# A change to a kernel

A Trainium2 kernel in raw Bass for eight cores. Each change is traced through the code before it is run; then its result is given, and at the end why.

## The inputs

From the reference program:

~~~python
D_MODEL = 2048
BATCH = 2
SEQ = 8192
DEPTH = 1
CHUNK = 128
A_HEADS = 8
A_WIDTH = D_MODEL
A_HEAD_DIM = A_WIDTH // A_HEADS
B_WIDTH = D_MODEL
CONV_WIDTH = 3
N_BRANCH = 2
DN_ALPHA = (2.0 * DEPTH) ** 0.25
DN_BETA = (8.0 * DEPTH) ** -0.25
LN_EPS = 1e-5
IN_WIDTHS = (A_WIDTH, A_WIDTH, A_WIDTH, B_WIDTH, B_WIDTH, B_WIDTH, B_WIDTH, D_MODEL, D_MODEL)
IN_COLS = 3 * A_WIDTH + 4 * B_WIDTH + N_BRANCH * D_MODEL
def setup_inputs(seed: int = 0) -> dict:
    key = jax.random.key(seed)
    ks = jax.random.split(key, 16)
    nrm = jax.random.normal
    x = nrm(ks[0], (BATCH, SEQ, D_MODEL), jnp.float32)
    w_in = nrm(ks[1], (DEPTH, D_MODEL, IN_COLS), jnp.float32) * D_MODEL ** -0.5
    b_gate = 0.02 * nrm(ks[2], (DEPTH, N_BRANCH * D_MODEL), jnp.float32)
    ln_v_g = 1.0 + 0.02 * nrm(ks[3], (DEPTH, A_WIDTH), jnp.float32)
    ln_v_b = 0.02 * nrm(ks[4], (DEPTH, A_WIDTH), jnp.float32)
    w_s = nrm(ks[5], (DEPTH, A_HEADS, CHUNK, CHUNK), jnp.float32) * (0.5 * CHUNK ** -0.5)
    b_s = 1.0 + 0.02 * nrm(ks[6], (DEPTH, A_HEADS, CHUNK), jnp.float32)
    conv_w = nrm(ks[7], (DEPTH, CONV_WIDTH, B_WIDTH), jnp.float32) * CONV_WIDTH ** -0.5
    conv_b = 0.02 * nrm(ks[8], (DEPTH, B_WIDTH), jnp.float32)
    w_oa = nrm(ks[9], (DEPTH, A_WIDTH, D_MODEL), jnp.float32) * (A_WIDTH ** -0.5 * DN_BETA)
    w_ob = nrm(ks[10], (DEPTH, B_WIDTH, D_MODEL), jnp.float32) * (B_WIDTH ** -0.5 * DN_BETA)
    w_out = nrm(ks[11], (DEPTH, D_MODEL, D_MODEL), jnp.float32) * (D_MODEL ** -0.5 * DN_BETA)
    ln_g = 1.0 + 0.02 * nrm(ks[12], (DEPTH, D_MODEL), jnp.float32)
    ln_b = 0.02 * nrm(ks[13], (DEPTH, D_MODEL), jnp.float32)
    return {"x": x, "w_in": w_in, "b_gate": b_gate, "ln_v_g": ln_v_g, "ln_v_b": ln_v_b,
            "w_s": w_s, "b_s": b_s, "conv_w": conv_w, "conv_b": conv_b,
            "w_oa": w_oa, "w_ob": w_ob, "w_out": w_out, "ln_g": ln_g, "ln_b": ln_b}
~~~

## The kernel

This version passes the check below. Parts that the changes do not touch are left out, as marked.

~~~python
import numpy as np
import concourse.bass as bass
import concourse.mybir as mybir
from concourse.bass_utils import run_bass_kernel_spmd
F32 = mybir.dt.float32
BF16 = mybir.dt.bfloat16
U8 = mybir.dt.uint8
ALU = mybir.AluOpType
AF = mybir.ActivationFunctionType
N_CORES = 8
D = 2048
KC = D // 128
SEQ = 8192
TOK = 2048
HALO = 2
LN_EPS = 1e-5
DN_ALPHA = 2.0 ** 0.25
NV = 8
NSLAB = 8 + 64 + 32
NQ = 160
NCH = TOK // 128
TILES = ((1, 1), (1, 0), (0, 1), (0, 0))
def q_u(h, tp): return 4 * h + 2 * tp
def q_z(h, tp): return 4 * h + 2 * tp + 1
def q_b(j, m, tp): return 32 + 8 * j + 2 * m + tp
def q_g(s, tp): return 96 + 2 * s + tp if s < 13 else 122 + 3 * tp + s - 13
def q_o(tp, pr, b, r): return 128 + 16 * tp + 4 * pr + 2 * b + r
def w_uz(h, m): return NV + 2 * h + m
def w_b(j, m): return NV + 16 + 4 * j + m
def w_g(s): return NV + 48 + s
def w_o(q): return NV + 64 + q - 128
SLAB_OF = [0] * NQ
SIDE_OF = [0] * NQ
for _tp in range(2):
    for _h in range(8):
        for _m in range(2):
            SLAB_OF[q_u(_h, _tp) + _m] = w_uz(_h, _m)
            SIDE_OF[q_u(_h, _tp) + _m] = _tp
    for _j in range(8):
        for _m in range(4):
            SLAB_OF[q_b(_j, _m, _tp)] = w_b(_j, _m)
            SIDE_OF[q_b(_j, _m, _tp)] = _tp
    for _s in range(16):
        SLAB_OF[q_g(_s, _tp)] = w_g(_s)
        SIDE_OF[q_g(_s, _tp)] = _tp
    for _q in range(128 + 16 * _tp, 144 + 16 * _tp):
        SLAB_OF[_q] = w_o(_q)
        SIDE_OF[_q] = (_q // 2) % 2
FIRST_Q = {w: SLAB_OF.index(w) for w in range(NV, NSLAB)}
LAST_Q = {w: NQ - 1 - SLAB_OF[::-1].index(w) for w in range(NV, NSLAB)}
V_ITEMS = [[(0, 0), (0, 1), (1, 0), (1, 1), (0, 2), (0, 3), (1, 2), (1, 3)]] + [[divmod(i, 4) for i in range(8)]] * 15
def v_head(g, hh): return 2 * (g // 4) + hh
def v_done(h): return 8 * (4 * (h // 2) + 3) + (8 if h % 2 else 4)
def mx_tiles(h, tp): return [4 * (4 * (h // 2) + 2 * tp + t) + 2 * (h % 2) + dh for t in range(2) for dh in range(2)]
LOAD_AT = {w: LAST_Q[w - 3] + 1 if w - 3 >= NV else 0 for w in range(NV + 2, NSLAB)}
SUMS_AT = {w: LAST_Q[w - 2] + 1 if w - 2 >= NV else 0 for w in range(NV + 1, NSLAB)}
W_OWN = w_g(15)
SUMS_AT[W_OWN] = FIRST_Q[W_OWN] - 1
def sums_of(w): return 2 if w == W_OWN else w % 2
DG = [(c, n) for p in range(2) for c in range(4) for n in (2 * p, 2 * p + 1)]
DG += [(c, n) for c in range(4, NCH) for n in range(4)]
NXY = 6
def build_program():
    nc = bass.Bass("TRN2", target_bir_lowering=False)
    xT_d = nc.dram_tensor("xT", [16, 128, 2048], F32, kind="ExternalInput").ap()
    xh_d = nc.dram_tensor("xh", [128, 32], F32, kind="ExternalInput").ap()
    xtok_d = nc.dram_tensor("xtok", [TOK, D], F32, kind="ExternalInput").ap()
    w_v_d = nc.dram_tensor("w_v", [8, 128, 4096], F32, kind="ExternalInput").ap()
    w_q_d = nc.dram_tensor("w_q", [64, 128, 4096], F32, kind="ExternalInput").ap()
    w_o_d = nc.dram_tensor("w_o", [16, 128, 4096], F32, kind="ExternalInput").ap()
    w_out_d = nc.dram_tensor("w_out", [4, 128, 8192], F32, kind="ExternalInput").ap()
    wsT_d = nc.dram_tensor("wsT", [128, 8 * 128], F32, kind="ExternalInput").ap()
    bs_t = nc.dram_tensor("bs", [8, 128], F32, kind="ExternalInput")
    pp_d = nc.dram_tensor("pp", [128, 128], F32, kind="ExternalInput").ap()
    lng_t = nc.dram_tensor("lng", [1, D], F32, kind="ExternalInput")
    lnb_t = nc.dram_tensor("lnb", [1, D], F32, kind="ExternalInput")
    out_d = nc.dram_tensor("out", [TOK, D], F32, kind="ExternalOutput").ap()
    mx_d = nc.dram_tensor("mx_s", [16, 128, 4, 512], F32).ap()
    y_d = nc.dram_tensor("y_s", [4, 128, 7, 8, 512], BF16).ap()
    g_d = nc.dram_tensor("g_s", [32, 128, 4, 512], F32).ap()
    wo_s = nc.dram_tensor("wo_s", [16, 128, 4096], BF16).ap()
    wf_s = nc.dram_tensor("wf_s", [4, 128, 8192], BF16).ap()
    mg_d = nc.dram_tensor("mg_s", [4, 128, 16, 512], BF16).ap()
    XB = 57344
    RAW_O = 2 * XB
    R2_O = RAW_O + 3 * 8192
    T_O = R2_O + 32768
    PP_O = T_O + 36864
    ST_O = PP_O + 576
    XH_O = ST_O + 2048
    ARENA = XH_O + 64
    assert ARENA <= 212000, ARENA
    arena = nc.alloc_sbuf_tensor("arena", [128, ARENA], U8)
    ps = nc.alloc_psum_tensor("ps", [128, 8, 512], F32)
    def view(off, nbytes, dt, pattern=None, **kw):
        v = arena[:, off:off + nbytes].bitcast(dt)
        if pattern is not None:
            v = v.rearrange(pattern, **kw)
        return v
    XR = [[view(s * XB + b * 8192, 8192, BF16, "p (k t) -> p k t", k=8) for b in range(7)] for s in range(2)]
    XRX = [[view(s * XB + b * 8192, 8192, BF16, "p (h k t) -> p k h t", h=2, k=8) for b in range(7)] for s in range(2)]
    XRF = [[view(s * XB + b * 8192, 8192, BF16) for b in range(7)] for s in range(2)]
    XTRA = [[view(R2_O + s * 16384 + b * 8192, 8192, BF16) for b in range(2)] for s in range(2)]
    def xplain(tp, par, j):
        if par == j:
            return XRF[tp][par]
        return XTRA[tp][0] if par == 0 else XTRA[tp][1]
    RAW = [view(RAW_O + i * 8192, 8192, BF16) for i in range(3)]
    SUMS_O = (R2_O, R2_O + 10240, T_O + 26624)
    SUMS = [view(o, 10240, BF16, "p (s k c) -> p s k c", s=5, k=8) for o in SUMS_O]
    SUMF = [view(o, 10240, BF16, "p (s f) -> p s f", s=5) for o in SUMS_O]
    S2 = [view(R2_O + 20480 + i * 2048, 2048, F32) for i in range(2)]
    TE = view(R2_O + 24576, 2048, F32)
    GB = view(R2_O + 26624, 2048, F32)
    GV = [view(T_O + i * 1024, 1024, F32) for i in range(12)]
    VH = [view(T_O + 12288 + i * 512, 512, BF16) for i in range(16)]
    CC = view(T_O + 20480, 8192, F32, "p (k t) -> p k t", k=16)
    WSB = view(T_O + 28672, 2048, BF16, "p (h t) -> p h t", h=8)
    MX = [view(T_O + 30720 + i * 2048, 2048, F32) for i in range(3)]
    MXB = view(T_O, 8192, F32, "p (s t) -> p s t", s=4)
    UB = view(T_O + 12288, 8192, F32, "p (s t) -> p s t", s=4)
    YS = view(T_O + 20512, 9216, BF16, "p (s t) -> p s t", s=9)
    SZ = [view(T_O + 30720 + i * 2048, 2048, F32) for i in range(2)]
    HB = [view(T_O + i * 8200, 8200, F32) for i in range(2)]
    TMP = view(T_O + 16400, 4096, F32)
    HBH = view(T_O, 16400, F32, "p (c t) -> p c t", c=2)[:, :, 0:2]
    GT = [view(T_O + i * 8192, 8192, F32, "p (s t) -> p s t", s=4) for i in range(2)]
    OG = [[view(T_O + (1 - b) * 16384 + r * 8192, 8192, F32, "p (s t) -> p s t", s=4) for r in range(2)] for b in range(2)]
    MGT = [view(o, 4096, BF16, "p (c t f) -> p c t f", c=2, t=2) for o in (T_O + 32768, R2_O + 28672)]
    WO = [view((n // 2) * XB + (n % 2) * 16384, 16384, BF16, "p (k n) -> p k n", k=KC) for n in range(4)]
    WOF = [view((n // 2) * XB + (n % 2) * 16384, 16384, BF16) for n in range(4)]
    MGS = [view(s * XB + 32768, 16384, BF16, "p (k t) -> p k t", k=KC) for s in range(2)]
    XY = [view(RAW_O + i * 8192, 8192, F32) for i in (2, 0, 3, 1, 4, 5)]
    LNG = view(T_O, 8192, F32)
    LNB = view(T_O + 8192, 8192, F32)
    PP = view(PP_O, 512, F32)
    STAT = view(ST_O, 2048, F32)
    XHS = STAT[:, 160:164]
    XHALO = view(XH_O, 64, BF16, "p (k t) -> p k t", k=KC)
    S_WSF = view(16384, 4096, F32, "p (h t) -> p h t", h=8)
    S_WSF2 = view(16384, 4096, F32)
    S_BS = view(20480, 4096, F32, "p (h t) -> p h t", h=8)
    S_ONE = view(24576, 512, F32)
    NHALF = STAT[:, 128:136]
    EPS_AP = STAT[:, 144:145]
    def pp_lnvg(dc): return PP[:, dc:dc + 1]
    def pp_lnvb(dc): return PP[:, 16 + dc:16 + dc + 1]
    def pp_convw(k, g): return PP[:, 32 + k * 16 + g:32 + k * 16 + g + 1]
    def pp_convb(g): return PP[:, 80 + g:80 + g + 1]
    def pp_bgate(i): return PP[:, 96 + i:96 + i + 1]
    def mv_of(g): return STAT[:, 32 + (g % 2) * 16:48 + (g % 2) * 16].rearrange("p (c t) -> p c t", c=8)
    def rs_of(g): return STAT[:, 64 + (g % 2) * 16:72 + (g % 2) * 16]
    def ve_of(g): return STAT[:, 96 + (g % 2) * 16:104 + (g % 2) * 16]
    def last_blocks(): return [XY[(NCH - 1) % NXY][:, n * 512:(n + 1) * 512] for n in range(4)]
    def d_base(c): return 192 + (c % 6) * 48
    def b21(q): return ps[:, 4 * (q % 2), :]
    def b12(q): return ps[:, 4 * (q % 2) + 1, :]
    def b11(q): return ps[:, 4 * (q % 2) + 2, :]
    def b22(q): return ps[:, 4 * (q % 2) + 3, :]
    def bank(q, k): return (b22, b21, b12, b11)[k](q)
    def plain(w, i, j): return RAW[w % 3].rearrange("p (j i k c) -> p j i k c", j=2, i=2, k=8)[:, j, i]
    def plainf(w, i, j): return RAW[w % 3].rearrange("p (j i f) -> p j i f", j=2, i=2)[:, j, i]
    s_wc = nc.alloc_semaphore("s_wc")
    s_set = nc.alloc_semaphore("s_set")
    s_setp = nc.alloc_semaphore("s_setp")
    s_ones = nc.alloc_semaphore("s_ones")
    s_tri = nc.alloc_semaphore("s_tri")
    s_pp = nc.alloc_semaphore("s_pp")
    s_wsd = nc.alloc_semaphore("s_wsd")
    s_bsd = nc.alloc_semaphore("s_bsd")
    s_xh = nc.alloc_semaphore("s_xh")
    s_x = [nc.alloc_semaphore("s_x%d" % i) for i in range(8)]
    s_raw = [nc.alloc_semaphore("s_raw%d" % i) for i in range(3)]
    s_v = nc.alloc_semaphore("s_v")
    s_gv = nc.alloc_semaphore("s_gv")
    s_dv = nc.alloc_semaphore("s_dv")
    s_rs = nc.alloc_semaphore("s_rs")
    s_mp = nc.alloc_semaphore("s_mp")
    s_mx = nc.alloc_semaphore("s_mx")
    s_mxs = [nc.alloc_semaphore("s_mxs%d" % i) for i in range(3)]
    s_xs = nc.alloc_semaphore("s_xs")
    s_ws = nc.alloc_semaphore("s_ws")
    s_q = nc.alloc_semaphore("s_q")
    s_st = nc.alloc_semaphore("s_st")
    s_s2 = nc.alloc_semaphore("s_s2")
    s_con = nc.alloc_semaphore("s_con")
    s_mxl = nc.alloc_semaphore("s_mxl")
    s_um = nc.alloc_semaphore("s_um")
    s_y = nc.alloc_semaphore("s_y")
    s_yn = nc.alloc_semaphore("s_yn")
    s_ys = nc.alloc_semaphore("s_ys")
    s_hp = nc.alloc_semaphore("s_hp")
    s_ha = nc.alloc_semaphore("s_ha")
    s_hd = nc.alloc_semaphore("s_hd")
    s_tm = nc.alloc_semaphore("s_tm")
    s_cv = nc.alloc_semaphore("s_cv")
    s_gs = [nc.alloc_semaphore("s_gs%d" % i) for i in range(2)]
    s_yb = [[nc.alloc_semaphore("s_yb%d_%d" % (s, b)) for b in range(7)] for s in range(2)]
    s_og = [[[nc.alloc_semaphore("s_og%d_%d_%d" % (b, r, k)) for k in range(4)] for r in range(2)] for b in range(2)]
    s_mg = nc.alloc_semaphore("s_mg")
    s_ms = [[nc.alloc_semaphore("s_ms%d_%d" % (r, t)) for t in range(2)] for r in range(2)]
    s_wo = [nc.alloc_semaphore("s_wo%d" % i) for i in range(4)]
    s_ml = [nc.alloc_semaphore("s_ml%d" % i) for i in range(2)]
    s_ln = nc.alloc_semaphore("s_ln")
    s_xy = [nc.alloc_semaphore("s_xy%d" % i) for i in range(NXY)]
    s_d = nc.alloc_semaphore("s_d")
    s_res = nc.alloc_semaphore("s_res")
    s_bn = nc.alloc_semaphore("s_bn")
    s_ag = nc.alloc_semaphore("s_ag")
    s_sd = nc.alloc_semaphore("s_sd")
    s_rc = nc.alloc_semaphore("s_rc")
    s_nm = nc.alloc_semaphore("s_nm")
    s_lg = nc.alloc_semaphore("s_lg")
    s_lz = nc.alloc_semaphore("s_lz")
    s_lb = nc.alloc_semaphore("s_lb")
    s_out = [nc.alloc_semaphore("s_out%d" % i) for i in range(NXY)]
    def dv_st(g, c): return 25 * g + 2 * c + 1
    def dv_mv(g, c): return 25 * g + 2 * c + 2
    def dv_ve(g): return 25 * g + 17
    def dv_vh(g, c): return 25 * g + 18 + c
    def y_uz(h, tp): return 2 * h + tp
    def y_b(j, tp): return 16 + 2 * j + tp
    def run_pe(e):
        def raw(w):
            e.wait_ge(s_raw[w % 3], 16 * (w // 3 + 1))
        def product(out, lhs, rhs, more=False):
            for k in range(8):
                m = e.matmul(out, lhs[:, k], rhs[:, k], start=(k == 0 and not more), stop=(k == 7), skip_group_check=more)
            m.then_inc(s_q, 1)
        def v_group(g):
            tp, t = divmod(g % 4, 2)
            for i, (hh, c) in enumerate(V_ITEMS[g]):
                n = 8 * g + i
                h = v_head(g, hh)
                wv = RAW[h % 3].rearrange("p (k c) -> p k c", k=KC)
                if c == 0:
                    raw(h)
                if g < 4 and hh == 0 and c % 2 == 0:
                    e.wait_ge(s_x[2 * g + c // 2], 32)
                if n >= 4:
                    e.wait_ge(s_gv, n - 3)
                for k in range(KC):
                    xk = xplain(tp, k % 2, t).rearrange("p (h k t) -> p h k t", h=2, k=8)
                    m = e.matmul(ps[:, n % 4, 0:256], xk[:, c // 2, k // 2, (c % 2) * 128:(c % 2 + 1) * 128], wv[:, k, :],
                                 start=(k == 0), stop=(k == KC - 1))
                m.then_inc(s_v, 1)
        def mix(g):
            for i in range(4):
# ... lines 249 to 251 left out
                if g > 0:
                    e.wait_ge(s_mx, 4 * (g - 1) + i + 1)
                else:
                    e.wait_ge(s_set, 18)
                for c4 in range(4):
# ... lines 257 to 259 left out
        def halo_rows(q, w):
            for i in range(2):
                for k in range(KC):
                    m = e.matmul(b22(q)[:, 2 * i:2 * i + 2], plain(w, i, k % 2)[:, k // 2, :], XHALO[:, k, :], start=(k == 0), stop=(k == KC - 1))
            m.then_inc(s_hp, 1)
        def quad(q):
            w, s = SLAB_OF[q], SIDE_OF[q]
            j, ph = divmod(q - 32, 8)
            first_halo = 32 <= q < 96 and ph == 0
            second_halo = 32 <= q < 96 and ph == 2
            ysrc = 16 * ((q - 128) // 16 + 1) if q >= 128 else 0
            mov = XR[s] if q >= 128 else XRX[s]
            raw(w)
            e.wait_ge(s_ws, 5 * (w - NV) + 1)
            if q == 0:
                e.wait_ge(s_xs, 10)
            if first_halo or second_halo:
                if j == 0 and first_halo:
                    e.wait_ge(s_xh, 16)
                e.wait_ge(s_con, 4 * (q - 2) + 1)
                halo_rows(q, w)
            if q >= 2:
                e.wait_ge(s_con, 4 * (q - 2) + 2)
            else:
                e.wait_ge(s_gv, 125) if q == 0 else e.wait_ge(s_mx, 61)
            if ysrc:
                e.wait_ge(s_yb[s][0], ysrc)
            product(b21(q), SUMS[sums_of(w)][:, 1], mov[0])
            if q >= 2:
                e.wait_ge(s_con, 4 * (q - 2) + 3)
            else:
                e.wait_ge(s_gv, 126) if q == 0 else e.wait_ge(s_mx, 62)
            if ysrc:
                e.wait_ge(s_yb[s][3], ysrc)
            product(b12(q), plain(w, 0, 0), mov[3])
            if q >= 2:
                e.wait_ge(s_con, 4 * (q - 2) + 4)
            else:
                e.wait_ge(s_gv, 127) if q == 0 else e.wait_ge(s_mx, 63)
            if ysrc:
                e.wait_ge(s_yb[s][2], ysrc)
            e.wait_ge(s_ws, 5 * (w - NV) + 2)
            product(b11(q), SUMS[sums_of(w)][:, 0], mov[2])
            if q < 2:
                e.wait_ge(s_gv, 128) if q == 0 else e.wait_ge(s_mx, 64)
            if first_halo:
                e.wait_ge(s_ha, j + 1)
# ... lines 307 to 336 left out
        for q in range(1, NQ):
            quad(q)
        for dg, (c, n) in enumerate(DG):
            tb = c // 4
            if c == 0 or (c % 4 == 0 and n == 0):
                e.wait_ge(s_ml[tb % 2], 16 * (tb // 2 + 1))
                if c == 0:
                    e.wait_ge(s_wo[n], 16)
            if dg < 8:
                e.wait_ge(s_con, 4 * (159 if dg < 4 else 160))
            else:
                e.wait_ge(s_res, dg - 7)
            for k in range(KC):
# ... lines 350 to 352 left out
    def run_act(e):
        def second(q):
            e.wait_ge(s_q, 7 * q + 1)
            if q >= 2:
                e.wait_ge(s_st, 6 * (q - 2) + 1)
            e.activation(out=S2[q % 2], in_=b21(q), func=AF.Copy).then_inc(s_s2, 1)
        def tile_done(q, k):
            e.wait_ge(s_st, 6 * q + (3, 4, 5, 6)[k])
        def store_mg(u, r, t):
            tp, pr = divmod(u, 4)
            ee = 2 * pr + r
            e.wait_ge(s_mg, 4 * (2 * u + r) + (3 if t else 4))
            e.dma_start(out=mg_d[tp * 2 + t][:, 2 * ee:2 * ee + 2, :], in_=MGT[r][:, :, t, :]).then_inc(s_ms[r][t], 16)
        def last_tap(j, tp, c):
            cv = 2 * (2 * j + tp) + 1 - c
            e.wait_ge(s_con, 4 * q_b(j, 1, tp) + (2 if c else 4))
            e.wait_ge(s_cv, 2 * cv)
            e.activation(out=TMP, in_=HB[c][:, 2 + tp * 1024:1026 + tp * 1024], func=AF.Identity,
                         bias=pp_convb(2 * j + c), scale=pp_convw(2, 2 * j + c)).then_inc(s_tm, 1)
# ... lines 372 to 376 left out
        for h in range(8):
            for tp in range(2):
                n = y_uz(h, tp)
                q = q_u(h, tp)
                second(q)
                for k, (c, t) in enumerate(TILES):
                    tile_done(q, k)
                    if n > 0:
                        e.wait_ge(s_y, 4 * (n - 1) + k + 1)
                    else:
                        e.wait_ge(s_mp, 64)
                    e.activation(out=UB[:, 2 * c + t, :], in_=bank(q, k), func=AF.Gelu_apprx_tanh).then_inc(s_con, 1)
                q = q_z(h, tp)
                second(q)
                for k in range(4):
                    tile_done(q, k)
                    if 4 * n + k >= 2:
                        e.wait_ge(s_y, 4 * n + k - 1)
                    else:
                        for i in range(3):
                            e.wait_ge(s_mxs[i], 16 * len(range(i, 64, 3)))
                    e.activation(out=SZ[k % 2], in_=bank(q, k), func=AF.Silu).then_inc(s_con, 1)
        for j in range(8):
            for tp in range(2):
# ... lines 401 to 405 left out
                second(q)
                for k, (c, t) in enumerate(TILES):
                    tile_done(q, k)
                    e.wait_ge(s_y, 4 * y_b(j, 0))
# ... lines 410 to 423 left out
                second(q)
                for k in range(4):
                    tile_done(q, k)
                    e.wait_ge(s_y, 4 * n + k - 1)
                    e.activation(out=SZ[k % 2], in_=bank(q, k), func=AF.Silu).then_inc(s_con, 1)
        for q in range(96, 128):
            s = SLAB_OF[q] - w_g(0)
            i = q - 96
            second(q)
            for k, (c, t) in enumerate(TILES):
                tile_done(q, k)
                if k == 0:
                    e.wait_ge(s_y, 128)
                    e.wait_ge(s_gs[i % 2], 16 * (i // 2))
                e.activation(out=GT[i % 2][:, 2 * c + t, :], in_=bank(q, k), func=AF.Sigmoid,
                             bias=pp_bgate((s % 2) * 16 + (s // 2) * 2 + c)).then_inc(s_con, 1)
        for q in range(128, NQ):
            second(q)
            if q > 130 and (q - 1) // 2 % 2:
                u, r = (q - 129) // 4, (q - 1) % 2
                for t in (1, 0):
                    store_mg(u, r, t)
        for t in (1, 0):
            store_mg(7, 1, t)
        for c in range(NCH):
            so = d_base(c)
            e.wait_ge(s_ag, c + 1)
            if c >= 6:
                e.wait_ge(s_rc, 2 * (c - 6) + 1)
            e.activation(out=STAT[:, so + 28:so + 29], in_=STAT[:, so + 25:so + 26], func=AF.Sqrt, bias=EPS_AP).then_inc(s_sd, 1)
            e.wait_ge(s_rc, 2 * c + 2)
            for blk in [XY[c % NXY]] if c < NCH - 1 else last_blocks():
                e.activation(out=blk, in_=blk, func=AF.Identity, bias=STAT[:, so + 31:so + 32],
                             scale=STAT[:, so + 30:so + 31]).then_inc(s_nm, 1)
        for n in (1, 3):
            e.wait_ge(s_lz, n + 1)
            e.dma_start(out=out_d[(NCH - 1) * 128:, n * 512:(n + 1) * 512], in_=last_blocks()[n]).then_inc(s_out[(NCH - 1) % NXY], 16)
    def run_dve(e):
        def xsum(tp, b):
            i, j, op = {2: ((0, 0), (1, 1), ALU.add), 3: ((0, 1), (1, 1), ALU.subtract), 4: ((1, 0), (0, 0), ALU.subtract),
                        5: ((0, 0), (0, 1), ALU.add), 6: ((1, 0), (1, 1), ALU.add)}[b]
            for t in range(4):
                e.wait_ge(s_x[tp * 4 + t], 32)
            e.tensor_tensor(out=XRF[tp][b], in0=xplain(tp, *i), in1=xplain(tp, *j), op=op).then_inc(s_xs, 1)
        def wsum(w, i):
            k, (ai, aj), (bi, bj), op, used = ((1, (1, 0), (1, 1), ALU.add, 1), (0, (0, 0), (1, 1), ALU.add, 3),
                                               (3, (1, 0), (0, 0), ALU.subtract, 4), (2, (0, 0), (0, 1), ALU.add, 6),
                                               (4, (0, 1), (1, 1), ALU.subtract, 7))[i]
            if i == 0:
                e.wait_ge(s_raw[w % 3], 16 * (w // 3 + 1))
            if w == NV:
                e.wait_ge(s_v, 8 * 14)
            elif w == NV + 1:
                e.wait_ge(s_v, 128)
            elif w == W_OWN:
                e.wait_ge(s_ys, 16 * 32)
            else:
                e.wait_ge(s_q, 7 * LAST_Q[w - 2] + used)
            e.tensor_tensor(out=SUMF[sums_of(w)][:, k], in0=plainf(w, ai, aj), in1=plainf(w, bi, bj), op=op).then_inc(s_ws, 1)
        def begin(q):
            for w in range(NV + 1, NSLAB):
                if SUMS_AT[w] == q:
                    for i in range(5):
                        wsum(w, i)
        def t32(q):
            e.wait_ge(s_s2, q + 1)
            e.wait_ge(s_q, 7 * q + 2)
            e.tensor_tensor(out=TE, in0=b12(q), in1=S2[q % 2], op=ALU.subtract).then_inc(s_st, 1)
        def t321(q):
            e.wait_ge(s_st, 6 * q + 1)
            e.wait_ge(s_q, 7 * q + 3)
            e.tensor_tensor(out=TE, in0=TE, in1=b11(q), op=ALU.add).then_inc(s_st, 1)
        def d22(q):
            e.wait_ge(s_st, 6 * q + 2)
            e.wait_ge(s_q, 7 * q + 4)
            e.tensor_tensor(out=b22(q), in0=TE, in1=b22(q), op=ALU.add).then_inc(s_st, 1)
        def c22(q):
            t32(q)
            t321(q)
            d22(q)
        def g21(q):
            e.wait_ge(s_q, 7 * q + 5)
            e.tensor_tensor(out=GB, in0=TE, in1=b21(q), op=ALU.add).then_inc(s_st, 1)
        def g12(q):
            e.wait_ge(s_st, 6 * q + 4)
            e.wait_ge(s_q, 7 * q + 6)
            e.tensor_tensor(out=GB, in0=GB, in1=b12(q), op=ALU.subtract).then_inc(s_st, 1)
        def c11(q):
            e.wait_ge(s_st, 6 * q + 5)
            e.wait_ge(s_q, 7 * q + 7)
            e.tensor_tensor(out=b11(q), in0=GB, in1=b11(q), op=ALU.add).then_inc(s_st, 1)
        def mix_out(g, tiles):
            for i in tiles:
                n = 4 * g + i
                dc = 2 * v_head(g, i // 2) + i % 2
                e.wait_ge(s_mp, n + 1)
                if n >= 3:
                    e.wait_ge(s_mxs[n % 3], 16 * (n // 3))
                e.scalar_tensor_tensor(out=MX[n % 3].rearrange("p (c t) -> p c t", c=4),
                                       in0=ps[:, 4 + i, :].rearrange("p (c t) -> p c t", c=4), scalar=pp_lnvg(dc),
                                       in1=CC[:, dc, :].unsqueeze(1).broadcast_to([128, 4, 128]),
                                       op0=ALU.mult, op1=ALU.add).then_inc(s_mx, 1)
        def y_slot(k): return (1, 8, 7, 0)[k]
        def y_tile(n, k, qz, a):
            e.wait_ge(s_con, 4 * qz + k + 1)
            if k == 0 and n > 0:
                e.wait_ge(s_ys, 16 * n)
            e.tensor_tensor(out=YS[:, y_slot(k), :], in0=a, in1=SZ[k % 2], op=ALU.mult).then_inc(s_y, 1)
        def y_sums(n):
            e.wait_ge(s_y, 4 * n + 4)
            e.tensor_tensor(out=YS[:, 2, :], in0=YS[:, 0, :], in1=YS[:, 1, :], op=ALU.add).then_inc(s_yn, 1)
            e.tensor_tensor(out=YS[:, 3, :], in0=YS[:, 7, :], in1=YS[:, 1, :], op=ALU.subtract).then_inc(s_yn, 1)
            e.tensor_tensor(out=YS[:, 4, :], in0=YS[:, 8, :], in1=YS[:, 0, :], op=ALU.subtract).then_inc(s_yn, 1)
            e.tensor_tensor(out=YS[:, 5, :], in0=YS[:, 0, :], in1=YS[:, 7, :], op=ALU.add).then_inc(s_yn, 1)
            e.tensor_tensor(out=YS[:, 6, :], in0=YS[:, 8, :], in1=YS[:, 1, :], op=ALU.add).then_inc(s_yn, 1)
        def conv_of(j, tp, c): return 2 * (2 * j + tp) + 1 - c
        def conv1(j, tp, c):
            cv, o = conv_of(j, tp, c), tp * 1024
            e.wait_ge(s_tm, cv + 1)
            if tp == 0:
                e.wait_ge(s_hd, j + 1)
            e.scalar_tensor_tensor(out=TMP, in0=HB[c][:, o + 1:o + 1025], scalar=pp_convw(1, 2 * j + c), in1=TMP,
                                   op0=ALU.mult, op1=ALU.add).then_inc(s_cv, 1)
        def conv0(j, tp, c):
            cv, o = conv_of(j, tp, c), tp * 1024
            e.wait_ge(s_cv, 2 * cv + 1)
            e.scalar_tensor_tensor(out=HB[c][:, o:o + 1024], in0=HB[c][:, o:o + 1024], scalar=pp_convw(0, 2 * j + c), in1=TMP,
                                   op0=ALU.mult, op1=ALU.add).then_inc(s_cv, 1)
        e.memset(S_ONE, 1.0).then_inc(s_ones, 1)
        e.memset(NHALF, -0.5)
        e.memset(EPS_AP, LN_EPS).then_inc(s_set, 1)
        for g in range(16):
            MV, RS, VE = mv_of(g), rs_of(g), ve_of(g)
            for c in range(8):
                n = 8 * g + c
                st6 = STAT[:, (c % 2) * 16:(c % 2) * 16 + 6]
                e.wait_ge(s_gv, n + 1)
                e.bn_stats(out=st6, in_=GV[n % 12]).then_inc(s_dv, 1)
                e.wait_ge(s_dv, dv_st(g, c))
                e.bn_aggr(out=MV[:, c, :], in_=st6).then_inc(s_dv, 1)
            e.wait_ge(s_dv, dv_mv(g, 7))
            e.tensor_scalar(out=VE, in0=MV[:, :, 1], scalar1=LN_EPS, scalar2=None, op0=ALU.add).then_inc(s_dv, 1)
            if g > 0:
                mix_out(g - 1, (0, 1, 2))
            e.wait_ge(s_rs, g + 1)
            if g >= 2:
                e.wait_ge(s_mp, 4 * (g - 1))
            for c, (hh, c4) in enumerate(V_ITEMS[g]):
                e.tensor_scalar(out=VH[(g % 2) * 8 + hh * 4 + c4], in0=GV[(8 * g + c) % 12], scalar1=MV[:, c, 0:1], scalar2=RS[:, c:c + 1],
                                op0=ALU.subtract, op1=ALU.mult).then_inc(s_dv, 1)
            if g > 0:
                mix_out(g - 1, (3,))
            if g == 0:
# ... lines 577 to 581 left out
                for dc in range(16):
                    h = dc // 2
                    e.scalar_tensor_tensor(out=CC[:, dc, :], in0=ps[:, 4 + h // 4, (h % 4) * 128:(h % 4 + 1) * 128], scalar=pp_lnvb(dc),
                                           in1=S_BS[:, h, :], op0=ALU.mult, op1=ALU.add).then_inc(s_set, 1)
                e.wait_ge(s_set, 18)
            if 3 <= g <= 12:
# ... lines 588 to 591 left out
        for h in range(8):
            for tp in range(2):
# ... lines 594 to 610 left out
                g21(q)
                for k, (c, t) in enumerate(TILES):
                    e.wait_ge(s_um, 4 * n + k + 1)
                    y_tile(n, k, q, UB[:, 2 * c + t, :])
                    if k == 0:
                        g12(q)
                    elif k == 1:
                        c11(q)
                y_sums(n)
        def h_tile(j, tp, k):
            c, t = TILES[k]
            q = q_b(j, 1, tp)
            hb = HB[c][:, 2 + tp * 1024 + t * 512:514 + tp * 1024 + t * 512]
            if k == 0:
                e.wait_ge(s_con, 4 * q_b(j, 0, tp) + 4)
            e.wait_ge(s_st, 6 * q + 3 + k)
            e.tensor_tensor(out=hb, in0=hb, in1=bank(q, k), op=ALU.mult).then_inc(s_con, 1)
        def bb_tile(j, tp, k):
            c, t = TILES[k]
            q = q_b(j, 2, tp)
            cvt = HB[c][:, tp * 1024 + t * 512:512 + tp * 1024 + t * 512]
            e.wait_ge(s_st, 6 * q + 3 + k)
            e.wait_ge(s_cv, 4 * (2 * j + tp) + (2 if c else 4))
            e.tensor_tensor(out=cvt, in0=cvt, in1=bank(q, k), op=ALU.mult).then_inc(s_con, 1)
        def yb_tile(j, tp, k):
            c, t = TILES[k]
            e.wait_ge(s_con, 4 * q_b(j, 2, tp) + k + 1)
            y_tile(y_b(j, tp), k, q_b(j, 3, tp), HB[c][:, tp * 1024 + t * 512:512 + tp * 1024 + t * 512])
        for j in range(8):
# ... lines 640 to 661 left out
            e.tensor_tensor(out=HBH, in0=XHS.rearrange("p (c t) -> p c t", c=2),
                            in1=b22(q)[:, 0:4].rearrange("p (c t) -> p c t", c=2), op=ALU.mult).then_inc(s_hd, 1)
            t32(q)
            t321(q)
# ... lines 666 to 748 left out
        for q in range(128, NQ):
            u, b, r = (q - 128) // 4, (q // 2) % 2, q % 2
            begin(q)
            c22(q)
            for k, (c, t) in enumerate(TILES):
                if k == 1:
                    g21(q)
                elif k == 2:
                    g12(q)
                elif k == 3:
                    c11(q)
                e.wait_ge(s_st, 6 * q + 3 + k)
                e.wait_ge(s_og[b][r][k], 16 * (u + 1))
                og = OG[b][r][:, 2 * c + t, :]
                e.tensor_tensor(out=og, in0=og, in1=bank(q, k), op=ALU.mult).then_inc(s_con, 1)
        def scale_shift(c):
            so = d_base(c)
            e.wait_ge(s_sd, c + 1)
            e.reciprocal(out=STAT[:, so + 30:so + 31], in_=STAT[:, so + 28:so + 29]).then_inc(s_rc, 1)
            e.wait_ge(s_rc, 2 * c + 1)
            e.scalar_tensor_tensor(out=STAT[:, so + 31:so + 32], in0=STAT[:, so + 24:so + 25], scalar=-1.0,
                                   in1=STAT[:, so + 30:so + 31], op0=ALU.mult, op1=ALU.mult).then_inc(s_rc, 1)
        def gain(c):
            if c == 0:
                e.wait_ge(s_ln, 32)
            e.wait_ge(s_nm, c + 1)
            e.tensor_tensor(out=XY[c % NXY], in0=XY[c % NXY], in1=LNG, op=ALU.mult).then_inc(s_lg, 1)
        closed = []
        for dg, (c, n) in enumerate(DG):
            so = d_base(c)
            blk = XY[c % NXY][:, n * 512:(n + 1) * 512]
            e.wait_ge(s_xy[c % NXY], 16 * (c // NXY + 1))
            e.wait_ge(s_d, dg + 1)
            e.scalar_tensor_tensor(out=blk, in0=blk, scalar=float(DN_ALPHA), in1=ps[:, dg % 8, :], op0=ALU.mult,
                                   op1=ALU.add).then_inc(s_res, 1)
            e.wait_ge(s_res, dg + 1)
            if c >= 6 and n == 0:
                e.wait_ge(s_nm, c - 5)
            e.bn_stats(out=STAT[:, so + n * 6:so + (n + 1) * 6], in_=blk).then_inc(s_bn, 1)
            if closed and n in (0, 2) and closed[-1][1] == 0:
                scale_shift(closed[-1][0])
                closed[-1][1] = 1
            elif closed and n in (1, 3) and closed[-1][1] == 1:
                gain(closed[-1][0])
                closed[-1][1] = 2
            if n == 3:
                e.wait_ge(s_bn, dg + 1)
                e.bn_aggr(out=STAT[:, so + 24:so + 26], in_=STAT[:, so:so + 24]).then_inc(s_ag, 1)
                closed.append([c, 0])
        scale_shift(NCH - 1)
        for n, blk in enumerate(last_blocks()):
            e.wait_ge(s_nm, NCH + n)
            e.tensor_tensor(out=blk, in0=blk, in1=LNG[:, n * 512:(n + 1) * 512], op=ALU.mult).then_inc(s_lg, 1)
            e.wait_ge(s_lg, NCH + n)
            e.tensor_tensor(out=blk, in0=blk, in1=LNB[:, n * 512:(n + 1) * 512], op=ALU.add).then_inc(s_lz, 1)
    def run_pool(e):
        def load_slab(w):
            if w == NV + 64:
                e.wait_ge(s_wc, 16 * 24)
            src = w_v_d[w] if w < NV else w_q_d[w - NV] if w < NV + 64 else wo_s[(w - NV - 64) % 16]
            e.dma_start(out=RAW[w % 3], in_=src).then_inc(s_raw[w % 3], 16)
        def load_x(tp, j, half):
            for par in range(2):
                dst = xplain(tp, par, j)[:, half * 2048:(half + 1) * 2048]
                src = xT_d[((tp * 2 + j) * 2 + half) * 2 + par]
                e.dma_start(out=dst, in_=src).then_inc(s_x[tp * 4 + j * 2 + half], 16)
        def begin(q):
            for w in range(NV + 2, NSLAB):
                if LOAD_AT[w] == q:
                    if w == NV + 2:
                        e.wait_ge(s_v, 128)
                    else:
                        e.wait_ge(s_q, 7 * (LAST_Q[w - 3] + 1))
                    load_slab(w)
        load_slab(0)
        load_x(0, 0, 0)
        load_slab(1)
        load_x(0, 0, 1)
        load_x(0, 1, 0)
        load_x(0, 1, 1)
        load_x(1, 0, 0)
        load_x(1, 0, 1)
        load_x(1, 1, 0)
        load_x(1, 1, 1)
        load_slab(2)
        e.dma_start(out=XHALO, in_=xh_d.rearrange("p (k t) -> p k t", k=KC)).then_inc(s_xh, 16)
# ... lines 835 to 844 left out
        for h in range(8):
            for tp in range(2):
# ... lines 847 to 849 left out
                e.wait_ge(s_mxl, 16 * (n + 1))
                for k, (c, t) in enumerate(TILES):
                    u = UB[:, 2 * c + t, :]
                    e.wait_ge(s_con, 4 * q + k + 1)
                    e.tensor_tensor(out=u, in0=u, in1=MXB[:, 2 * c + t, :], op=ALU.mult).then_inc(s_um, 1)
                begin(q + 1)
        for q in range(32, 128):
            begin(q)
            if 34 <= q < 82 and q % 2 == 0:
                i = (q - 34) // 2
                e.wait_ge(s_q, 7 * q)
                if i < 16:
                    e.dma_start(out=wo_s[i], in_=w_o_d[i]).then_inc(s_wc, 16)
                else:
                    n, half = divmod(i - 16, 2)
                    e.dma_start(out=wf_s[n][:, half * 4096:(half + 1) * 4096],
                                in_=w_out_d[n][:, half * 4096:(half + 1) * 4096]).then_inc(s_wc, 16)
        for q in range(128, NQ):
            u, b, r = (q - 128) // 4, (q // 2) % 2, q % 2
            begin(q)
            if q == 158:
                e.wait_ge(s_q, 7 * 158)
                for n in range(2):
                    e.dma_start(out=WOF[n], in_=wf_s[n]).then_inc(s_wo[n], 16)
            if b == 1:
                for k, (c, t) in enumerate(TILES):
                    e.wait_ge(s_con, 4 * q + k + 1)
                    if k < 2 and u > 0:
                        e.wait_ge(s_ms[r][t], 16 * u)
                    e.tensor_tensor(out=MGT[r][:, c, t, :], in0=OG[0][r][:, 2 * c + t, :], in1=OG[1][r][:, 2 * c + t, :],
                                    op=ALU.add).then_inc(s_mg, 1)
        e.wait_ge(s_q, 7 * NQ)
        for n in range(2, 4):
            e.dma_start(out=WOF[n], in_=wf_s[n]).then_inc(s_wo[n], 16)
        e.wait_ge(s_ln, 32)
        for c in range(NCH - 1):
            e.wait_ge(s_lg, c + 1)
            e.tensor_tensor(out=XY[c % NXY], in0=XY[c % NXY], in1=LNB, op=ALU.add).then_inc(s_lb, 1)
    def run_sp(e):
        e.dma_start(out=PP, in_=pp_d).then_inc(s_pp, 16)
        e.wait_ge(s_x[0], 32)
        e.dma_start(out=S_WSF, in_=wsT_d.rearrange("p (h t) -> p h t", h=8)).then_inc(s_wsd, 16)
        e.dma_start(out=S_BS, in_=bass.AP(bs_t, 0, [[0, 128], [128, 8], [1, 128]])).then_inc(s_bsd, 16)
        def store_mx(g):
            tp, t = divmod(g % 4, 2)
            for i in range(4):
                n = 4 * g + i
                e.wait_ge(s_mx, n + 1)
                e.dma_start(out=mx_d[y_uz(v_head(g, i // 2), tp)][:, 2 * (i % 2) + t, :], in_=MX[n % 3]).then_inc(s_mxs[n % 3], 16)
        def load_mx(n):
            h, tp = divmod(n, 2)
            for i in mx_tiles(h, tp):
                e.wait_ge(s_mxs[i % 3], 16 * (i // 3 + 1))
            if n > 0:
                e.wait_ge(s_um, 4 * n)
            else:
                e.wait_ge(s_dv, dv_vh(15, 7))
            e.dma_start(out=MXB, in_=mx_d[n]).then_inc(s_mxl, 16)
        def store_y(n):
            e.wait_ge(s_yn, 5 * (n + 1))
            br, m = divmod(n, 16)
            i, tp = divmod(m, 2)
            e.dma_start(out=y_d[br * 2 + tp][:, :, i, :], in_=YS[:, 0:7, :]).then_inc(s_ys, 16)
        def gate_at(w, ee, tp): return q_g(2 * ee + w, tp) - 96
        Y_ORDER = (0, 3, 2, 5, 4, 1, 6)
        def load_y(br, tp, q, at):
            b = Y_ORDER[at]
            e.wait_ge(s_ys, 16 * (16 * br + 14 + tp + 1))
            e.wait_ge(s_q, 7 * q + at + 1)
            e.dma_start(out=XR[br][b], in_=y_d[br * 2 + tp][:, b]).then_inc(s_yb[br][b], 16)
        def load_og(b, r, k, u):
            tp, pr = divmod(u, 4)
            c, t = TILES[k]
            i = gate_at(b, 2 * pr + r, tp)
            e.wait_ge(s_gs[i % 2], 16 * (i // 2 + 1))
            e.dma_start(out=OG[b][r][:, 2 * c + t], in_=g_d[i][:, 2 * c + t]).then_inc(s_og[b][r][k], 16)
        def load_xy(c):
            e.dma_start(out=XY[c % NXY], in_=xtok_d[c * 128:(c + 1) * 128, :]).then_inc(s_xy[c % NXY], 16)
        for g in range(15):
            store_mx(g)
# ... lines 930 to 963 left out
        for u in range(8):
# ... lines 965 to 977 left out
            for r in range(2):
                for k in range(4):
                    e.wait_ge(s_mg, 4 * (2 * u + r) + k + 1)
                    load_og(0, r, k, u + 1)
                if u == 3 and r == 0:
                    load_y(1, 1, 143, 0)
                    load_y(1, 1, 143, 1)
                elif u == 3:
                    for at in range(2, 7):
                        load_y(1, 1, 143, at)
                    for k in range(4):
                        load_og(1, 0, k, 4)
                if u != 3 or r == 1:
                    for k in range(4):
                        load_og(1, r, k, u + 1)
        e.wait_ge(s_q, 7 * NQ)
        load_xy(3)
        for r in range(2):
            e.wait_ge(s_ms[r][1], 16 * 4)
        e.dma_start(out=MGS[1], in_=mg_d[1]).then_inc(s_ml[1], 16)
        e.wait_ge(s_st, 6 * NQ)
        load_xy(4)
        load_xy(5)
        for r in range(2):
            for t in range(2):
                e.wait_ge(s_ms[r][t], 16 * 8)
        e.dma_start(out=LNG, in_=bass.AP(lng_t, 0, [[0, 128], [1, D]])).then_inc(s_ln, 16)
        e.dma_start(out=LNB, in_=bass.AP(lnb_t, 0, [[0, 128], [1, D]])).then_inc(s_ln, 16)
        for c in range(NCH - 1):
            e.wait_ge(s_lb, c + 1)
            e.dma_start(out=out_d[c * 128:(c + 1) * 128, :], in_=XY[c % NXY]).then_inc(s_out[c % NXY], 16)
            if c + NXY < NCH:
                e.wait_ge(s_out[c % NXY], 16 * (c // NXY + 1))
                load_xy(c + NXY)
            if c in (4, 8):
                tb = c // 4 + 1
                e.wait_ge(s_d, 4 * c)
                e.dma_start(out=MGS[tb % 2], in_=mg_d[tb]).then_inc(s_ml[tb % 2], 16)
        for n in (0, 2):
            e.wait_ge(s_lz, n + 1)
            e.dma_start(out=out_d[(NCH - 1) * 128:, n * 512:(n + 1) * 512], in_=last_blocks()[n]).then_inc(s_out[(NCH - 1) % NXY], 16)
        for i in range(NXY):
            e.wait_ge(s_out[i], 16 * (len(range(i, NCH, NXY)) + (3 if i == (NCH - 1) % NXY else 0)))
    with nc.Block() as block:
        @block.tensor
        def _(e):
            run_pe(e)
        @block.scalar
        def _(e):
            run_act(e)
        @block.vector
        def _(e):
            run_dve(e)
        @block.gpsimd
        def _(e):
            run_pool(e)
        @block.sync
        def _(e):
            run_sp(e)
    return nc
_NC_CACHE = {}
def _get_program():
    if "nc" not in _NC_CACHE:
        _NC_CACHE["nc"] = build_program()
    return _NC_CACHE["nc"]
def _prepare(x, w_in, b_gate, ln_v_g, ln_v_b, w_s, b_s, conv_w, conv_b, w_oa, w_ob, w_out, ln_g, ln_b,
             cores=range(N_CORES)):
    x = np.asarray(x, dtype=np.float32)
    f = lambda a: np.ascontiguousarray(np.asarray(a, dtype=np.float32))
    w_in0 = f(w_in[0])
    w_v = f(w_in0[:, D:2 * D].reshape(16, 128, 8, 256).transpose(2, 1, 0, 3)).reshape(8, 128, 4096)
    def quad_slabs(w):
        return w.reshape(8, 2, 128, -1, 2, 128).transpose(3, 2, 1, 4, 0, 5).reshape(-1, 128, 4096)
# ... lines 1051 to 1084 left out
def kernel(x, w_in, b_gate, ln_v_g, ln_v_b, w_s, b_s, conv_w, conv_b, w_oa, w_ob, w_out, ln_g, ln_b):
    in_maps = _prepare(x, w_in, b_gate, ln_v_g, ln_v_b, w_s, b_s, conv_w, conv_b, w_oa, w_ob, w_out, ln_g, ln_b)
    nc = _get_program()
    res = run_bass_kernel_spmd(nc, in_maps, core_ids=list(range(N_CORES)))
    out = np.empty((2, SEQ, D), np.float32)
    for c in range(N_CORES):
        b = c // (SEQ // TOK)
        s0 = (c % (SEQ // TOK)) * TOK
        out[b, s0:s0 + TOK, :] = res.results[c]["out"]
    return out
~~~

## The check

Each version is built for the chip and then run in the instruction-level simulator with its race detector on. The run must end, and the outputs must be finite and agree with the reference within bounds. A version can fail by a data race, a semaphore race, a deadlock, NaN or inf, wrong values, a read of memory that it has not written, or a refusal by the build. The simulator fills memory that was never written with NaN and refuses most reads of bytes that still belong to an earlier tile.

## Change 1, to the kernel above

~~~diff
--- before.py
+++ after.py
@@ -57,7 +57,7 @@
 W_OWN = w_g(15)
 SUMS_AT[W_OWN] = FIRST_Q[W_OWN] - 1
 def sums_of(w): return 2 if w == W_OWN else w % 2
-DG = [(c, n) for p in range(2) for c in range(4) for n in (2 * p, 2 * p + 1)]
+DG = [(c, n) for n in range(4) for c in range(4)]
 DG += [(c, n) for c in range(4, NCH) for n in range(4)]
 NXY = 6
 def build_program():
@@ -211,7 +211,9 @@
     s_rc = nc.alloc_semaphore("s_rc")
     s_nm = nc.alloc_semaphore("s_nm")
     s_lg = nc.alloc_semaphore("s_lg")
-    s_lz = nc.alloc_semaphore("s_lz")
+    s_lz = [nc.alloc_semaphore("s_lz%d" % n) for n in range(4)]
+    s_lm = nc.alloc_semaphore("s_lm")
+    s_lq = nc.alloc_semaphore("s_lq")
     s_lb = nc.alloc_semaphore("s_lb")
     s_out = [nc.alloc_semaphore("s_out%d" % i) for i in range(NXY)]
     def dv_st(g, c): return 25 * g + 2 * c + 1
@@ -452,11 +454,11 @@
                 e.wait_ge(s_rc, 2 * (c - 6) + 1)
             e.activation(out=STAT[:, so + 28:so + 29], in_=STAT[:, so + 25:so + 26], func=AF.Sqrt, bias=EPS_AP).then_inc(s_sd, 1)
             e.wait_ge(s_rc, 2 * c + 2)
-            for blk in [XY[c % NXY]] if c < NCH - 1 else last_blocks():
+            for blk in [XY[c % NXY]] if c < NCH - 1 else last_blocks()[3:1:-1]:
                 e.activation(out=blk, in_=blk, func=AF.Identity, bias=STAT[:, so + 31:so + 32],
                              scale=STAT[:, so + 30:so + 31]).then_inc(s_nm, 1)
-        for n in (1, 3):
-            e.wait_ge(s_lz, n + 1)
+        for n in (1, 2):
+            e.wait_ge(s_lz[n], 1)
             e.dma_start(out=out_d[(NCH - 1) * 128:, n * 512:(n + 1) * 512], in_=last_blocks()[n]).then_inc(s_out[(NCH - 1) % NXY], 16)
     def run_dve(e):
         def xsum(tp, b):
@@ -785,22 +787,29 @@
             if c >= 6 and n == 0:
                 e.wait_ge(s_nm, c - 5)
             e.bn_stats(out=STAT[:, so + n * 6:so + (n + 1) * 6], in_=blk).then_inc(s_bn, 1)
-            if closed and n in (0, 2) and closed[-1][1] == 0:
-                scale_shift(closed[-1][0])
-                closed[-1][1] = 1
-            elif closed and n in (1, 3) and closed[-1][1] == 1:
-                gain(closed[-1][0])
-                closed[-1][1] = 2
+            if closed and closed[0][1] == 0:
+                scale_shift(closed[0][0])
+                closed[0][1] = 1
+            elif closed:
+                gain(closed.pop(0)[0])
             if n == 3:
                 e.wait_ge(s_bn, dg + 1)
                 e.bn_aggr(out=STAT[:, so + 24:so + 26], in_=STAT[:, so:so + 24]).then_inc(s_ag, 1)
                 closed.append([c, 0])
         scale_shift(NCH - 1)
-        for n, blk in enumerate(last_blocks()):
-            e.wait_ge(s_nm, NCH + n)
-            e.tensor_tensor(out=blk, in0=blk, in1=LNG[:, n * 512:(n + 1) * 512], op=ALU.mult).then_inc(s_lg, 1)
-            e.wait_ge(s_lg, NCH + n)
-            e.tensor_tensor(out=blk, in0=blk, in1=LNB[:, n * 512:(n + 1) * 512], op=ALU.add).then_inc(s_lz, 1)
+        so = d_base(NCH - 1)
+        e.wait_ge(s_rc, 2 * NCH)
+        for n, blk in enumerate(last_blocks()[:2]):
+            e.scalar_tensor_tensor(out=blk, in0=blk, scalar=STAT[:, so + 24:so + 25], in1=LNG[:, n * 512:(n + 1) * 512],
+                                   op0=ALU.subtract, op1=ALU.mult).then_inc(s_lm, 1)
+            e.wait_ge(s_lm, n + 1)
+            e.scalar_tensor_tensor(out=blk, in0=blk, scalar=STAT[:, so + 30:so + 31], in1=LNB[:, n * 512:(n + 1) * 512],
+                                   op0=ALU.mult, op1=ALU.add).then_inc(s_lz[n], 1)
+        blk = last_blocks()[2]
+        e.wait_ge(s_nm, NCH + 1)
+        e.tensor_tensor(out=blk, in0=blk, in1=LNG[:, 1024:1536], op=ALU.mult).then_inc(s_lm, 1)
+        e.wait_ge(s_lm, 3)
+        e.tensor_tensor(out=blk, in0=blk, in1=LNB[:, 1024:1536], op=ALU.add).then_inc(s_lz[2], 1)
     def run_pool(e):
         def load_slab(w):
             if w == NV + 64:
@@ -885,6 +894,11 @@
         for c in range(NCH - 1):
             e.wait_ge(s_lg, c + 1)
             e.tensor_tensor(out=XY[c % NXY], in0=XY[c % NXY], in1=LNB, op=ALU.add).then_inc(s_lb, 1)
+        blk = last_blocks()[3]
+        e.wait_ge(s_nm, NCH)
+        e.tensor_tensor(out=blk, in0=blk, in1=LNG[:, 1536:2048], op=ALU.mult).then_inc(s_lq, 1)
+        e.wait_ge(s_lq, 1)
+        e.tensor_tensor(out=blk, in0=blk, in1=LNB[:, 1536:2048], op=ALU.add).then_inc(s_lz[3], 1)
     def run_sp(e):
         e.dma_start(out=PP, in_=pp_d).then_inc(s_pp, 16)
         e.wait_ge(s_x[0], 32)
@@ -1013,8 +1027,8 @@
                 tb = c // 4 + 1
                 e.wait_ge(s_d, 4 * c)
                 e.dma_start(out=MGS[tb % 2], in_=mg_d[tb]).then_inc(s_ml[tb % 2], 16)
-        for n in (0, 2):
-            e.wait_ge(s_lz, n + 1)
+        for n in (0, 3):
+            e.wait_ge(s_lz[n], 1)
             e.dma_start(out=out_d[(NCH - 1) * 128:, n * 512:(n + 1) * 512], in_=last_blocks()[n]).then_inc(s_out[(NCH - 1) % NXY], 16)
         for i in range(NXY):
             e.wait_ge(s_out[i], 16 * (len(range(i, NCH, NXY)) + (3 if i == (NCH - 1) % NXY else 0)))
~~~

### Trace

1. The diff, hunk by hunk.
 - `DG`: the first 16 pairs become n-outer, c-inner. This touches PE order, PSUM bank `dg % 8`, `WO[n]`, `XY[c]` and the STAT slots.
 - Semaphores: `s_lz` becomes a list of four; `s_lm` and `s_lq` are new.
 - `run_act`: chunk 15 is normalised only in blocks 3, then 2; its stores are n = 1, 2, each waiting on `s_lz[n]`.
 - `run_dve`: `closed` becomes a queue read from its front. The tail does blocks 0 and 1 by itself, and block 2 after ACT.
 - `run_pool`: a tail for block 3 on `s_nm`, `s_lq`, `s_lz[3]`.
 - `run_sp`: the last stores are n = 0, 3.

2. `DG` on PE. The new order is dg 0..3 = (0,0),(1,0),(2,0),(3,0), dg 4 = (0,1), dg 8 = (0,2), dg 12 = (0,3), dg 15 = (3,3), dg 16 = (4,0). Is each `WO[n]` waited for before its first use? `if c == 0: e.wait_ge(s_wo[n], 16)` fires at dg 0, 4, 8, 12, which is the first use of each n. `s_ml[0]` at 16 is taken at dg 0. At dg 16, c = 4 and n = 0 take `s_ml[1]` at 16. The matmul lines themselves are left out; the printed DVE side reads `ps[:, dg % 8, :]`.

3. Banks. dg 0..3 wait `s_con` 636, so quads 0..158 are consumed; banks 0..3 belonged to even quads, the last being 158. dg 4..7 wait 640, covering quad 159 on banks 4..7. From dg 8, `s_res >= dg - 7` means that the DVE read of dg - 8 from the same bank is complete. All of these depend on dg alone, so the reordering leaves them sound.

4. Could the earlier need for XY[3] stall? DVE now meets c = 3 at dg 3. `load_xy(3)` follows `e.wait_ge(s_q, 7 * NQ)`, and PE finishes the quads before any DG matmul. The loads of XY 0..2 are in left-out lines. PE at dg 8 needs `WO[2]`, which Pool issues after the same `s_q` count. Nothing printed in that chain needs a later DG step. XY[4] and XY[5] wait `s_st` 960, complete before DVE enters the DG loop.

5. MGS reuse. SP at c = 4 waits `s_d` 16 and overwrites MGS[0]. The first 16 items are still exactly tb = 0, so they are done. At c = 8, `s_d` 32 covers chunks 4..7 in MGS[1]. At c = 12 PE wants `s_ml[1]` at 32, which that load provides.

6. The `closed` queue by hand. At dg 0..11 it is empty. At dg 12 chunk 0 is appended after `s_bn >= 13`, which covers its statistics from dg 0, 4, 8, 12.
 dg 13: `scale_shift(0)`, append 1. dg 14: `gain(0)`, append 2. dg 15: `scale_shift(1)`, append 3. dg 16: `gain(1)`. dg 17, 18: chunk 2. dg 19: `scale_shift(3)`, append 4. dg 20: `gain(3)`. dg 21, 22: chunk 4. dg 23: nothing waiting, append 5. dg 24, 25: chunk 5.
 From there chunk c closes at 4c+3, is scaled at 4c+4 and gained at 4c+5. Chunk 14 is gained at dg 61; chunk 15 closes at dg 63. Thus `s_lg` reaches 15, the most that Pool asks for.

7. Can `scale_shift` and ACT lock? `scale_shift(0)` at dg 13 waits `s_sd` 1; ACT gives it after `s_ag` 1 from dg 12. `gain(0)` waits `s_nm` 1, which needs `s_rc` 2, issued at dg 13, and `s_ln` 32, which comes from SP after `s_ms` counts of the quad phase. `scale_shift(1)` waits `s_sd` 2, which needs `s_ag` 2 from dg 13. Every wait looks back, so no cycle forms.

8. Chunk reuse with delayed chunks. dg 24 needs XY[0] reloaded: gain(0) at dg 14, Pool's `s_lb` 1, SP's store and `load_xy(6)`. dg 36 (c = 9) needs gain(3), dg 20; dg 40 needs gain(4), dg 22; dg 44 needs gain(5), dg 25. Each gain precedes the step that needs it. SP's in-order wait on `s_d` 16 at c = 4 is also met by then.

9. STAT slots. Four chunks are open at once, in slots 0..3 of six, and the largest index is 192 + 240 + 47 = 479 of 512. The slot of c = 6 is rewritten at dg 24 after `s_nm >= 1`; that ACT normalisation followed `s_rc` 2 and its own Sqrt read, so reads of +24, +25, +30 and +31 are finished.

10. The `s_nm` counts at the tail. Chunks 0..14 give 15. `last_blocks()[3:1:-1]` is indices 3, 2, so block 3 makes 16 and block 2 makes 17. Pool waits `NCH` = 16 for block 3; DVE waits 17 for block 2. Only ACT increments it, in queue order; the Trainium skill describes ScalarE's queue as strict FIFO.

11. The DVE tail, blocks 0 and 1. The two operations give ((x − mean)·LNG)·rstd + LNB, the same formula as scale and shift. Is mean readable? bn_aggr's `s_ag` 16 is passed through ACT's `s_sd` 16, which `scale_shift(15)` waits for. Is rstd complete? `e.wait_ge(s_rc, 2 * NCH)` is 32, the total of two per chunk. The Trainium skill warns that the pipeline flush does not make a Vector read-after-write safe; here the in-place pairs are split by `s_lm` 1, 2 and 3. The earlier bn_stats reads are closed by `s_bn` 64.

12. Who touches which columns? DVE has 0..1023; ACT writes 1536..2047 and 1024..1535; Pool takes 1536..2047 only after `s_nm` 16. ACT and DVE both read STAT +30 without writing. LNG and LNB are loaded: DVE passed `s_ln` 32 in `gain(0)`, Pool before its loop. Pool's operands are all SBUF fp32, legal for it, and `s_lq` separates its two in-place operations.

13. Stores. ACT waits `s_lz[1]`, `s_lz[2]`; SP waits `s_lz[0]`, `s_lz[3]`. Each semaphore has one increment and one waiter, which matters because blocks now finish on two engines. `s_out[3]` collects chunks 3 and 9 plus four blocks: 6·16 = 96, equal to 16·(3 + 3). The tail increments follow `load_xy(15)`, issued after SP's wait for 32, so they cannot meet it early.

14. New semaphores: five more, about 116 in all, below the 256 on the core, of which some are reserved. No SBUF is added.

15. Forecast. No fault was found. The riskiest new access is the DVE tail reading mean and rstd straight from STAT while ACT normalises the other half; `e.wait_ge(s_rc, 2 * NCH)` closes it, with the disjoint columns of step 12. The version is expected to pass.

Verdict before the run: it passes the check (chance of passing: 94 in 100).

### Result

The version passed the check. It also gave the right result on a Trainium2 chip.

## Why change 1 passed

A near version deadlocked:

~~~text
DeadlockException: Deadlock detected!
simulate(): machine quiescent with 5 timeline(s) still parked — deadlock:
  Core 0: DVE waits for ACT, ACT waits for DVE.
  Core 0: DVE is stuck at I-23936 (EventSemaphore, just before kernel.py:769): s_sd (Sem199) is 1 and must be >= 4. ACT I-17530 (Activation, kernel.py:455) would add 1, but comes 3 instructions after I-17527, where ACT is stuck; 14 more instructions would add to it.
  Core 0: ACT is stuck at I-17527 (EventSemaphore, just before kernel.py:458): s_rc (Sem200) is 0 and must be >= 2. DVE I-23937 (Reciprocal, kernel.py:769) would add 1, but comes 1 instruction after I-23936, where DVE is stuck; 25 more instructions would add to it.
[cut]
~~~

From that version to this one:

~~~diff
--- before.py
+++ after.py
@@ -788,10 +788,9 @@
                 e.wait_ge(s_nm, c - 5)
             e.bn_stats(out=STAT[:, so + n * 6:so + (n + 1) * 6], in_=blk).then_inc(s_bn, 1)
-            if closed and n in (0, 2) and closed[-1][1] == 0:
-                scale_shift(closed[-1][0])
-                closed[-1][1] = 1
-            elif closed and n in (1, 3) and closed[-1][1] == 1:
-                gain(closed[-1][0])
-                closed[-1][1] = 2
+            if closed and closed[0][1] == 0:
+                scale_shift(closed[0][0])
+                closed[0][1] = 1
+            elif closed:
+                gain(closed.pop(0)[0])
             if n == 3:
                 e.wait_ge(s_bn, dg + 1)
~~~

The n-outer `DG` closes four chunks in a row: chunks 0, 1, 2 and 3 at dg 12 to 15. ACT runs chunk by chunk in strict order: after the Sqrt of chunk c it waits `e.wait_ge(s_rc, 2 * c + 2)` before the next Sqrt. DVE must therefore scale chunks from 0 upwards. The queue does so: `scale_shift(closed[0][0])` and `closed.pop(0)` give chunk 0 at dg 13 and 14, chunk 1 at dg 15 and 16, chunk 2 at dg 17 and 18, chunk 3 at dg 19 and 20.

The near version kept `closed[-1]`. At dg 13 to 15, n is 3 and the newest entry still has state 0, so neither arm fires. At dg 16, n is 0 and the newest entry is chunk 3, so `scale_shift(3)` comes first. That is the message: `s_sd` is 1 and must be at least 4, which is c + 1 for c = 3, while ACT, done with chunk 0's Sqrt, needs `s_rc` at least 2 and finds 0. The Reciprocal that would raise it stands one instruction behind DVE's wait.

In the kernel before the change chunk 0 closed at dg 9 and chunk 1 at dg 11, with dg 10 (n = 2) and dg 11 (n = 3) between them to scale and gain chunk 0, so the newest was also the oldest unfinished. The rule comes from the code's waits, and the message confirms it.

The trace in hindsight. The forecast was right. Steps 6 and 7 decided it: the hand run gives each chunk in ACT's order, and every wait on `s_sd`, `s_nm` and `s_rc` looks back. Step 15 ranks the STAT reads of the tail as riskiest, while the near run shows that the order of `closed` was the place that breaks. Steps 2 and 4 rested partly on left-out matmul lines and loads of XY 0 to 2; the pass settles that doubt for the simulator, and the correct chip result was reported separately.

To carry over. When a work list is reordered so that several items close before any is finished, list the order in which the helper engine's in-order waits need them and check that the consumer takes the oldest unfinished item, not the newest.
